# A change to a kernel

A Trainium2 kernel in Tile. Each change is traced through the code before it is run; then its result is given, and at the end why.

## The inputs

From the reference program:

~~~python
D_MODEL = 1024
BATCH = 1
SEQ = 512
DEPTH = 2
GRID_W = 64
CTX_LEN = 256
HEAD_DIM = 64
ATTN_WIDTH = D_MODEL // 2
ATTN_HEADS = ATTN_WIDTH // HEAD_DIM
KV_HEADS = ATTN_HEADS // 4
GQA_GROUP = ATTN_HEADS // KV_HEADS
Q_BLOCK = 128
ATTN_SCALE = HEAD_DIM ** -0.5
ROPE_THETA = 10000.0
ROPE_NF = HEAD_DIM // 4
DN_WIDTH = D_MODEL - ATTN_WIDTH
DN_DIM = 64
DN_HEADS = DN_WIDTH // DN_DIM
DN_SCALE = DN_DIM ** -0.5
CONV_K = 5
CHUNK = 64
N_GROUPS = 4
EXPERTS_PER_GROUP = 8
N_EXPERTS = N_GROUPS * EXPERTS_PER_GROUP
TOP_K = 2
EXPERT_FF = D_MODEL // 4
MOE_BLOCK = 128
EPS = 1e-6
PROJ_SIZES = (ATTN_WIDTH, KV_HEADS * HEAD_DIM, KV_HEADS * HEAD_DIM, 3 * DN_WIDTH, DN_WIDTH, 2 * DN_HEADS, 2 * DN_HEADS)
PROJ_DIM = sum(PROJ_SIZES)
SPLIT_IDX = tuple(int(v) for v in np.cumsum(PROJ_SIZES)[:-1])
kernel_name = "hybrid_gqa_gdn_hmoe_diffusion_trunk"
_drawn_inputs = setup_inputs
def setup_inputs(seed: int = 0) -> dict:
    key = jax.random.key(seed)
    ks = jax.random.split(key, 24)
    f32 = jnp.float32
    nrm = lambda k, shape, s: jax.random.normal(k, shape, f32) * s
    gain = lambda k, shape: 1.0 + 0.05 * jax.random.normal(k, shape, f32)
    dt = jnp.exp(jax.random.uniform(ks[10], (DEPTH, 2, DN_HEADS), f32, math.log(1e-3), math.log(1e-1)))
    return {
        "x": nrm(ks[0], (BATCH, SEQ, D_MODEL), 1.0),
        "c": nrm(ks[1], (BATCH, D_MODEL), 1.0),
        "ctx": nrm(ks[2], (BATCH, CTX_LEN, D_MODEL), 1.0),
        "c_ctx": nrm(ks[3], (D_MODEL,), 1.0),
        "ada_w": nrm(ks[4], (DEPTH, D_MODEL, 6 * D_MODEL), 0.5 * D_MODEL ** -0.5),
        "ada_b": nrm(ks[5], (DEPTH, 6 * D_MODEL), 0.01),
        "norm_mix_w": gain(ks[6], (DEPTH, D_MODEL)),
        "norm_ffn_w": gain(ks[7], (DEPTH, D_MODEL)),
        "w_in": nrm(ks[8], (DEPTH, D_MODEL, PROJ_DIM), D_MODEL ** -0.5),
        "q_norm_w": gain(ks[9], (DEPTH, HEAD_DIM)),
        "k_norm_w": gain(ks[11], (DEPTH, HEAD_DIM)),
        "conv_w": nrm(ks[12], (DEPTH, CONV_K, 3 * DN_WIDTH), CONV_K ** -0.5),
        "dn_A_log": jnp.log(jax.random.uniform(ks[13], (DEPTH, 2, DN_HEADS), f32, 1.0, 16.0)),
        "dn_dt_bias": dt + jnp.log(-jnp.expm1(-dt)),
        "dn_norm_w": gain(ks[14], (DEPTH, DN_DIM)),
        "w_out": nrm(ks[15], (DEPTH, D_MODEL, D_MODEL), D_MODEL ** -0.5),
        "rg_w": nrm(ks[16], (DEPTH, D_MODEL, N_GROUPS), D_MODEL ** -0.5),
        "rg_b": nrm(ks[17], (DEPTH, N_GROUPS), 0.01),
        "re_w": nrm(ks[18], (DEPTH, D_MODEL, N_EXPERTS), D_MODEL ** -0.5),
        "re_b": nrm(ks[19], (DEPTH, N_EXPERTS), 0.01),
        "w1": nrm(ks[20], (DEPTH, N_EXPERTS, D_MODEL, EXPERT_FF), D_MODEL ** -0.5),
        "w3": nrm(ks[21], (DEPTH, N_EXPERTS, D_MODEL, EXPERT_FF), D_MODEL ** -0.5),
        "w2": nrm(ks[22], (DEPTH, N_EXPERTS, EXPERT_FF, D_MODEL), EXPERT_FF ** -0.5),
        "final_norm_w": gain(ks[23], (D_MODEL,)),
    }
def setup_inputs(seed=0):
    import zlib
    import numpy as np
    out = dict(_drawn_inputs(seed))
    spreads = {}
    factors = {'ada_b': 3.284,
     'q_norm_w': 8.0,
     'k_norm_w': 8.0,
     'dn_norm_w': 3.62,
     'rg_b': 24.218,
     're_b': 5.218}
    for name, (base, spread) in spreads.items():
        noise = np.random.default_rng([zlib.crc32(name.encode()), seed]).standard_normal(out[name].shape)
        drawn = base * np.exp(spread * noise) if base else spread * noise
        out[name] = __import__('jax').numpy.asarray(drawn.astype(out[name].dtype))
    for name, factor in factors.items():
        out[name] = (out[name] * factor).astype(out[name].dtype)
    return out
~~~

## The kernel

This version passes the check below. Parts that the changes do not touch are left out, as marked.

~~~python
import math
from contextlib import ExitStack
import numpy as np
import concourse.bass as bass
import concourse.tile as tile
import concourse.bacc as bacc
from concourse import mybir
from concourse.bass_utils import run_bass_kernel_spmd
from concourse._compat import with_exitstack
F32 = mybir.dt.float32
F32R = mybir.dt.float32r
I32 = mybir.dt.int32
AF = mybir.ActivationFunctionType
OP = mybir.AluOpType
# ... lines 15 to 17 left out
P = 128
D = 1024
NT = 6
NCTX = 2
DEPTH = 2
NH = 8
HD = 64
# ... lines 25 to 33 left out
def const_table():
# ... lines 35 to 37 left out
    def put(name, a):
# ... lines 39 to 43 left out
        parts.append(a)
        off += a.shape[1]
    p = np.arange(P)
    put("ident", np.eye(P))
# ... lines 48 to 58 left out
    same = (p[:, None] // 64) == (p[None, :] // 64)
    put("same", same)
    put("cum0", same & (p[:, None] <= p[None, :]))
    put("cum1", same & (p[:, None] >= p[None, :]))
    hs = np.zeros((P, 2))
    hs[:64, 0] = 1.0
    hs[64:, 1] = 1.0
    put("half", hs)
    ind = np.zeros((P, 2, 64))
    ind[:64, 0] = 1.0
    ind[64:, 1] = 1.0
    put("ind", ind)
    put("id2", np.tile(np.eye(64), (2, 1)))
    put("quad", np.stack([(p // 32) % 2 == 0, (p // 32) % 2 == 1], 1).astype(np.float32))
    put("before", p[:, None] < p[None, :])
    put("ones", np.ones((P, P)))
    put("iota", np.broadcast_to(np.arange(P), (P, P)))
    put("tok", p[:, None] + 128 * np.arange(NT)[None, :])
    rows = 512 // 64
    n = np.arange(512)
    pos = np.stack([n // 64, n % 64], -1).astype(np.float32)
    inv = (np.float32(10000.0) ** (-np.arange(16, dtype=np.float32) / np.float32(16)))
    ang = pos[..., None] * inv.astype(np.float32)
    put("cos", np.cos(ang).reshape(4, P, 32).transpose(1, 0, 2))
    put("sin", np.sin(ang).reshape(4, P, 32).transpose(1, 0, 2))
    return np.ascontiguousarray(np.concatenate(parts, 1)), cols
# ... lines 85 to 92 stand in the diff
PAIRS = (((0, 0), (0, 1), (1, 0), (1, 1)), ((2, 0), (2, 1), (5, 0), (5, 1)), ((3, 0), (3, 1), (4, 0), (4, 1)))
TILE_ORDER = (0, 1, 3, 4, 2, 5)
def gc(t):
    return t * P + (4 if t >= NCTX else 0)
class Model:
    def __init__(self, ctx, tc, t):
        self.tc, self.nc, self.t = tc, tc.nc, t
        self.cp = ctx.enter_context(tc.tile_pool(name="const", bufs=1, side=L))
        self.ps = ctx.enter_context(tc.tile_pool(name="ps", bufs=1, space=PSUM))
        self.dr = ctx.enter_context(tc.tile_pool(name="dr", bufs=1, space=DRAM))
        cst = self.cp.tile([P, CST.shape[1]], F32, name="cst")
        self.nc.sync.dma_start(cst, t["cst"])
        self.C = {k: cst[:, o:o + n] for k, (o, n) in CCOL.items()}
        self.ident = self.C["ident"]
    def pool(self, name, side=R):
        return self.tc.tile_pool(name=name, bufs=1, side=side, reuse_waits="tile")
    def psA(self, name):
        return self.ps.tile([P, 512], F32, tag="a", bufs=3, name=name)
    def psC(self, name):
        return self.ps.tile([P, 512], F32, tag="c", bufs=3, name=name)
    def psS(self, name):
        return self.ps.tile([P, 1024], F32, tag="s", bufs=1, name=name)
    def rsq(self, pool, a, name):
        nc = self.nc
        n = a.shape[1]
# ... lines 118 to 120 left out
        for _ in range(3):
# ... lines 122 to 125 left out
    def bcast(self, pool, src, name, bufs=1):
# ... lines 127 to 130 left out
    def wload(self, pool, src, bufs, name, w=0):
        k, m = src.shape[1], src.shape[2]
        raw = pool.tile([P, w or k * m], F32, tag="raw", bufs=bufs, name=name)
        self.nc.sync.dma_start(raw[:, :k * m].rearrange("p (k m) -> p k m", k=k), src)
        return raw[:, :k * m].rearrange("p (k m) -> p k m", k=k)
    def mm3(self, ps, ah, al, bh, bl, nk, first=True, last=True):
        n = 0
        for k in range(nk):
            for a, b in ((ah, bh), (ah, bl), (al, bh)):
                self.nc.tensor.matmul(ps, a(k), b(k), start=(first and n == 0), stop=(last and n == 3 * nk - 1))
                n += 1
    def cond(self):
        nc, t = self.nc, self.t
        cc = self.cp.tile([P, 8, 2], F32, name="cc")
        nc.sync.dma_start(cc[:, :, 0], t["c"][0].rearrange("(p k) -> p k", k=8))
        nc.sync.dma_start(cc[:, :, 1], t["c_ctx"].rearrange("(p k) -> p k", k=8))
        th = self.cp.tile([P, 8, 2], F32, name="cth")
        nc.scalar.activation(th, cc, AF.Tanh, scale=0.5)
        nc.vector.tensor_scalar(cc, cc, 0.5, None, op0=OP.mult)
        sc = self.cp.tile([P, 8, 32], F32, name="scp")
        nc.vector.memset(sc, 0.0)
        nc.vector.scalar_tensor_tensor(sc[:, :, 0:2], th, 1.0, cc, op0=OP.add, op1=OP.mult)
        self.sc = sc
        self.md = [self.dr.tile([2, 6 * D], F32, name="md%d" % i) for i in range(DEPTH)]
    def ada_unit(self, i, c0, pool, bufs):
        nc, t = self.nc, self.t
# ... lines 157 to 170 stand in the diff
        nc.sync.dma_start(self.md[i][:, c0:c0 + UNIT], mo)
    def ada(self, i, ch, pool, bufs=3):
        for u in range(4):
            self.ada_unit(i, ch * D + u * UNIT, pool, bufs)
    def norm_mix(self, i, xsrc, pool, hpool):
        nc, t = self.nc, self.t
        nT = pool.tile([P, 8, NT * P], F32, name="nT", tag="nT", bufs=1)
        for (t0, t1) in ((0, 2), (2, 6)):
            xs = []
            for tt in range(t0, t1):
                x = pool.tile([P, D], F32, tag="xn", bufs=4, name="xn")
                nc.sync.dma_start(x, xsrc(tt))
                sq = pool.tile([P, D], F32, tag="sq", bufs=1, name="sq")
                ss = pool.tile([P, 1], F32, tag="ss", bufs=2, name="ss")
                nc.scalar.activation(sq, x, AF.Square, accum_out=ss)
                nc.vector.tensor_scalar(ss, ss, 1.0 / D, EPS, op0=OP.mult, op1=OP.add)
                r = self.rsq(pool, ss, "rx")
                nc.vector.tensor_scalar(x, x, r, None, op0=OP.mult)
                xs.append(x)
            n = (t1 - t0) * P
            for k in range(8):
                ps = self.psC("nps")
                for j, x in enumerate(xs):
                    nc.tensor.transpose(ps[:, j * P:(j + 1) * P], x.rearrange("p (q k) -> p k q", k=8)[:, k, :], self.ident)
                nc.scalar.activation(nT[:, k, t0 * P:t1 * P], ps[:, :n], AF.Copy)
# ... lines 196 to 204 left out
        hh = hpool.tile([P, 8, NT * P], F32R, name="hh")
        hl = hpool.tile([P, 8, NT * P], F32R, name="hl")
        for k in range(8):
            for v, (a, b) in ((1, (0, 256)), (0, (256, 768))):
                nc.vector.tensor_scalar(nT[:, k, a:b], nT[:, k, a:b], sw[:, v, k:k + 1], m[:, v, 0, k:k + 1], op0=OP.mult, op1=OP.add)
            nc.scalar.activation(hh[:, k, :], nT[:, k, :], AF.Copy)
            eng = nc.gpsimd if k % 3 == 2 else nc.vector
            eng.tensor_tensor(hl[:, k, :], nT[:, k, :], hh[:, k, :], op=OP.subtract)
        return hh, hl
    def mix_params(self, i, pool):
# ... lines 215 to 233 left out
        ab = pool.tile([P, 2, 16], F32, name="ab16", tag="ab16")
# ... lines 235 to 243 left out
        ps = self.psC("cw")
        nc.tensor.transpose(ps[:, :60], cr, self.ident[:60, :60])
        cw = pool.tile([P, 5, 12], F32, name="cw", tag="cw")
        nc.scalar.activation(cw, ps[:, :60], AF.Copy, scale=0.5)
        return dict(wqk=wqk, rc=rc, rs=rs, ab=ab, dw=dw, cw=cw)
    def wunit(self, i, c0, n, pool):
        nc = self.nc
        raw = self.wload(pool, self.t["w_in"][i].rearrange("(p k) n -> p k n", k=8)[:, :, c0:c0 + n], 1, "wraw", WU)
        hi = pool.tile([P, WU], F32R, tag="whi", bufs=2, name="wh")[:, :8 * n].rearrange("p (k n) -> p k n", k=8)
        lo = pool.tile([P, WU], F32R, tag="wlo", bufs=2, name="wl")[:, :8 * n].rearrange("p (k n) -> p k n", k=8)
        for h in range(2):
            ks = slice(4 * h, 4 * h + 4)
            nc.scalar.activation(hi[:, ks], raw[:, ks], AF.Copy)
            nc.gpsimd.tensor_tensor(lo[:, ks], raw[:, ks], hi[:, ks], op=OP.subtract)
        return hi, lo
    def proj_nat(self, hh, hl, wh, wl, n, tiles, evac):
        for tt in tiles:
            ps = self.psA("pn")
# ... lines 262 to 264 left out
    def proj_conv(self, i, hh, hl, wh, wl, cw, f, fl, dst, pool, bufs):
# ... lines 266 to 274 left out
        for a, b, o in segs:
            ps = self.psA("pt")
            self.mm3(ps[:, :b - a], lambda k: wh[:, k, wc], lambda k: wl[:, k, wc], lambda k: hh[:, k, a:b], lambda k: hl[:, k, a:b], 8)
            nc.scalar.activation(xin[:, o:o + b - a], ps[:, :b - a], AF.Copy)
# ... lines 279 to 284 left out
    def qk_unit(self, mp, j, g, nh, qt, pool):
        nc = self.nc
        T = NT - qt
        x = g[:, qt:, :nh * HD].rearrange("p t (h d) -> p t h d", d=HD)
        sq = pool.tile([P, NT, UNIT], F32, tag="qsq", bufs=1, name="qsq")
        s4 = sq[:, qt:, :nh * HD].rearrange("p t (h d) -> p t h d", d=HD)
        nc.scalar.activation(s4, x, AF.Square)
        ss = pool.tile([P, T, nh], F32, tag="qss%d" % (T * nh), bufs=1, name="qss")
        nc.vector.tensor_reduce(ss, s4, axis=AX.X, op=OP.add)
        sf = ss.rearrange("p t h -> p (t h)")
        nc.vector.tensor_scalar(sf, sf, 1.0 / HD, EPS, op0=OP.mult, op1=OP.add)
        r = self.rsq(pool, sf, "qr").rearrange("p (t h) -> p t h", t=T)
        nc.vector.tensor_tensor(x, x, r[:, :, :, None].to_broadcast([P, T, nh, HD]), op=OP.mult)
        for tt in range(qt, NCTX):
            xs = g[:, tt, :nh * HD].rearrange("p (h d) -> p h d", d=HD)
            nc.gpsimd.tensor_tensor(xs, xs, mp["wqk"][:, j, None, :].to_broadcast([P, nh, HD]), op=OP.mult)
        for tt in range(NCTX, NT):
            xs = g[:, tt, :nh * HD].rearrange("p (h d) -> p h d", d=HD)
            y = sq[:, tt, :nh * HD].rearrange("p (h d) -> p h d", d=HD)
            tab = lambda k: mp[k][:, j, tt - NCTX]
            for b in range(2):
                src = xs.rearrange("p h (a b f) -> p h a b f", a=2, b=2)[:, :, :, 1 - b, :]
                dst = y.rearrange("p h (a b f) -> p h a b f", a=2, b=2)[:, :, :, b, :]
                nc.vector.tensor_tensor(dst, src, tab("rs")[:, :, b, :][:, None, :, :].to_broadcast([P, nh, 2, 16]), op=OP.mult)
            nc.gpsimd.tensor_tensor(xs, xs, tab("rc").rearrange("p a b f -> p (a b f)")[:, None, :].to_broadcast([P, nh, HD]), op=OP.mult)
            nc.gpsimd.tensor_tensor(xs, xs, y, op=OP.add)
    def kv_stacks(self, qd, pool):
        nc = self.nc
# ... lines 313 to 324 stand in the diff
            n = b - a
            ps = self.psA("kt")
            for tt in range(t0, t1):
                nc.tensor.transpose(ps[:, (tt - t0) * P:(tt - t0 + 1) * P], x[:, tt, :], self.ident)
            for e in range(2):
                o, q = 64 * e, 64 * (1 - e)
                nc.scalar.activation(ka[o:o + 64, e, a:b], ps[o:o + 64, :n], AF.Copy)
                nc.scalar.activation(ka[q:q + 64, e, a:b], ps[o:o + 64, :n], AF.Copy)
                nc.vector.tensor_tensor(kb[o:o + 64, e, a:b], ps[o:o + 64, :n], ka[o:o + 64, e, a:b], op=OP.subtract)
                nc.vector.tensor_copy(kb[q:q + 64, e, a:b], kb[o:o + 64, e, a:b])
        return ka, kb, vs
    def attn_head(self, h, qs, st, nq, nk, full, pool):
        nc = self.nc
# ... lines 338 to 344 stand in the diff
            for a in range(0, K, 512):
                b = min(K, a + 512)
                nc.tensor.matmul(ps[:, a:b], qt, ka[:, g, a:b], start=True, stop=False)
# ... lines 348 to 375 stand in the diff
        nc.vector.tensor_tensor(full[o:o + 64, :n], pv[o:o + 64, :n], tmp[o:o + 64, :n], op=OP.add)
    def attn_pair(self, st, qd, atd, pr, q0, nq, nk, pool):
        nc = self.nc
        n = nq * P
        x = pool.tile([P, 4, P], F32, tag="ql", bufs=2, name="ql")
        nc.sync.dma_start(x[:, :nq], qd[:, q0:q0 + nq, pr * P:(pr + 1) * P])
        ps = self.psA("qt")
        for q in range(nq):
            nc.tensor.transpose(ps[:, q * P:(q + 1) * P], x[:, q, :], self.ident)
        qs = pool.tile([P, 2, 512], F32R, tag="qs", bufs=2, name="qs")
        for e in range(2):
            o, r = 64 * e, 64 * (1 - e)
            nc.scalar.activation(qs[o:o + 64, e, :n], ps[o:o + 64, :n], AF.Copy)
            nc.vector.tensor_tensor(qs[r:r + 64, e, :n], ps[o:o + 64, :n], qs[o:o + 64, e, :n], op=OP.subtract)
        full = pool.tile([P, 512], F32, tag="fu", bufs=1, name="fu")
        for e in range(2):
            yield from self.attn_head(2 * pr + e, qs[:, e], st, nq, nk, full, pool)
        nc.sync.dma_start(atd[:, pr, q0 * P:(q0 + nq) * P], full[:, :n])
    def delta_scalars(self, mp, ba, ss, sp, pool):
        nc = self.nc
        sh = [P, 2, NT, NH]
        nat = ba.rearrange("p t (b d h) -> p b d t h", b=2, d=2)
        beta = sp.tile(sh, F32, name="beta", tag="beta")
        gr = sp.tile(sh, F32, name="gr", tag="gr")
        tmp = pool.tile(sh, F32, name="dtmp", tag="dtmp")
        tmp2 = pool.tile(sh, F32, name="dtmp2", tag="dtmp2")
        for d in range(2):
            nc.scalar.activation(beta[:, d], nat[:, 0, d], AF.Tanh, scale=0.5)
            dtb = mp["ab"][:, 1, d * NH:(d + 1) * NH]
            nc.vector.tensor_tensor(gr[:, d], nat[:, 1, d], dtb[:, None, :].to_broadcast([P, NT, NH]), op=OP.add)
# ... lines 406 to 410 left out
        for d in range(2):
            na = mp["ab"][:, 0, d * NH:(d + 1) * NH]
            nc.vector.tensor_tensor(gr[:, d], gr[:, d], na[:, None, :].to_broadcast([P, NT, NH]), op=OP.mult)
        a = pool.tile([P, 2 * NT * NH], F32, name="ssa96", tag="ssa96")
        nc.vector.tensor_scalar(a, ss[:, :96], EPS, None, op0=OP.add)
        r = self.rsq(pool, a, "r96").rearrange("p (a t h) -> p a t h", a=2, t=NT)
        a = a.rearrange("p (a t h) -> p a t h", a=2, t=NT)
        fq = sp.tile([P, NT, NH], F32, name="fq", tag="fq")
        nc.vector.tensor_scalar(fq, r[:, 0], HD ** -0.5, None, op0=OP.mult)
        nk = sp.tile([P, NT, NH], F32, name="nk", tag="nk")
        nc.vector.tensor_tensor(nk, a[:, 1], r[:, 1], op=OP.mult)
        r2 = pool.tile([P, NT, NH], F32, name="r2", tag="r2")
# ... lines 423 to 425 left out
        pg = self.psC("pg")
        for d in range(2):
            nc.tensor.matmul(pg[:, d * 48:(d + 1) * 48], self.C["cum%d" % d], gr[:, d].rearrange("p t h -> p (t h)"), start=True, stop=True)
        nc.tensor.matmul(pg[:, 96:192], self.C["same"], gr.rearrange("p d t h -> p (d t h)"), start=True, stop=True)
        gcum = sp.tile(sh, F32, name="gcum", tag="gcum")
        flat = lambda x: x.rearrange("p d t h -> p (d t h)")
        nc.scalar.activation(flat(gcum), pg[:, :96], AF.Copy)
        nc.vector.tensor_tensor(flat(tmp), pg[:, 96:192], flat(gcum), op=OP.subtract)
        sc = sp.tile([P, 3, 2, NT, NH], F32, name="sct", tag="sct")
# ... lines 435 to 438 left out
        pe = self.psC("pe")
# ... lines 440 to 443 left out
        el = sp.tile([P, 2, 2, NT, 4], F32, name="el", tag="el")
        nc.scalar.activation(el.rearrange("p c d t r -> p (c d t r)"), pe[:, :96], AF.Exp)
        return dict(bp=beta, gr=gr, gcum=gcum, fq=fq, nk=nk, sc=sc, el=el)
    def delta_kk(self, tt, dT, need, pool):
        nc = self.nc
        res = []
        for src in ((1, 0) if need else (1,)):
            sb = pool.tile([P, 512], F32, tag="kk", bufs=2, name="kks")
            pp = [self.psC("kk%d" % e) for e in range(2)]
            for h in range(NH):
                e = h % 2
                r = 64 * e
                for c2 in range(2):
                    cc = gc(tt) + 64 * c2
                    nc.tensor.matmul(pp[e][64 * c2:64 * c2 + 64, (h // 2) * 64:(h // 2 + 1) * 64], dT[1][r:r + 64, h // 2, cc:cc + 64], dT[src][r:r + 64, h // 2, cc:cc + 64],
                                     start=True, stop=True, tile_position=(r, 64 * c2))
            for e in range(2):
                nc.scalar.activation(sb.rearrange("p (r e i) -> p e r i", e=2, i=64)[:, e], pp[e][:, :256].rearrange("p (r i) -> p r i", i=64), AF.Copy)
            res.append(sb)
        return res
    def delta_intra(self, tt, d, kk, sc, uo, ad, db, pool):
        nc = self.nc
        gx = pool.tile([P, NH, HD], F32, tag="gx", bufs=1, name="gx")
        nc.gpsimd.tensor_tensor(gx, sc["gr"][:, d, tt, :, None].to_broadcast([P, NH, HD]), self.C["run%d" % d][:, None, :].to_broadcast([P, NH, HD]), op=OP.mult)
        pg = self.psC("gb")
        nc.tensor.matmul(pg, self.C["same"], gx.rearrange("p h i -> p (h i)"), start=True, stop=True)
        dd = pool.tile([P, 512], F32, tag="dd", bufs=2, name="dd")
        d3 = dd.rearrange("p (h i) -> p h i", i=HD)
        nc.vector.tensor_tensor(d3, pg.rearrange("p (h i) -> p h i", i=HD), sc["gcum"][:, d, tt, :, None].to_broadcast([P, NH, HD]), op=OP.subtract)
        nc.vector.tensor_tensor(d3, d3, self.C["mask%d" % d][:, None, :].to_broadcast([P, NH, HD]), op=OP.min)
        nc.scalar.activation(dd, dd, AF.Exp)
        nc.gpsimd.tensor_tensor(d3, d3, sc["bp"][:, d, tt, :, None].to_broadcast([P, NH, HD]), op=OP.mult)
# ... lines 476 to 483 left out
        nc.scalar.activation(uo, u3[:, :, 32 * qb:32 * qb + 32], AF.Copy)
        ud = pool.tile([P, NH, 32], F32, tag="ud", bufs=2, name="ud")
        nc.scalar.activation(ud, u3[:, :, 0:32], AF.Copy, scale=self.C["quad"][:, 0:1])
        nc.vector.scalar_tensor_tensor(ud, u3[:, :, 32:64], self.C["quad"][:, 1:2], ud, op0=OP.mult, op1=OP.add)
        src = ud
        if d == 1:
            src = pool.tile([P, NH, 32], F32, tag="utr", bufs=1, name="utr")
            nc.vector.transpose(src, ud)
        nc.sync.dma_start(db.rearrange("h q j i -> (q j) h i"), src)
    def delta_subst(self, db, dy, pool):
# ... lines 494 to 499 left out
        for j in range(31):
# ... lines 501 to 504 left out
            nc.vector.tensor_tensor(Y[:, j + 1:32, 0:w], Y[:, j + 1:32, 0:w], T3, op=OP.subtract)
        nc.sync.dma_start(dy.rearrange("h q r c -> (h q) r c"), Y)
    def delta_merge(self, tt, d, dy, uo, xd, pool):
        nc = self.nc
        yt = pool.tile([P, NH, 32], F32, tag="yt", bufs=1, name="yt")
        yl = pool.tile([P, NH, 32], F32, tag="yl", bufs=2, name="yl")
# ... lines 511 to 513 left out
        x = pool.tile([P, NH, HD], F32, tag="xm", bufs=2, name="xm")
        for q in range(2):
            nc.scalar.activation(x[:, :, 32 * q:32 * q + 32], xb, AF.Copy, scale=self.C["quad"][:, q:q + 1])
# ... lines 517 to 519 left out
        ps = self.psC("mg1")
        for c2 in range(2):
            ra, rb = 32 * (2 * c2 + qa), 32 * (2 * c2 + qb)
            for h in range(NH):
                nc.tensor.matmul(ps[rb:rb + 32, h * 32:(h + 1) * 32], uo[ra:ra + 32, h, :], xt[ra:ra + 32, h, :], start=True, stop=True, tile_position=(ra, rb))
            nc.scalar.activation(g[rb:rb + 32, :], ps[rb:rb + 32, :256], AF.Copy, scale=-1.0)
        ps = self.psC("mg2")
        for c2 in range(2):
            ra, rb = 32 * (2 * c2 + qa), 32 * (2 * c2 + qb)
            for h in range(NH):
                nc.tensor.matmul(ps[ra:ra + 32, h * 32:(h + 1) * 32], g[rb:rb + 32, h * 32:(h + 1) * 32], xb[rb:rb + 32, h, :], start=True, stop=True, tile_position=(rb, ra))
            nc.scalar.activation(x[ra:ra + 32, :, cb], ps[ra:ra + 32, :256].rearrange("p (h i) -> p h i", h=NH), AF.Copy)
        nc.sync.dma_start(xd[tt, d], x.rearrange("p h i -> p (h i)"))
    def delta_nat(self, tt, dT, vd, need, pool):
        nc = self.nc
        res = []
        for j in ((1, 0) if need else (1,)):
            ps = self.psC("kn")
            for pr in range(4):
                nc.tensor.transpose(ps[:, pr * P:(pr + 1) * P], dT[j][:, pr, gc(tt):gc(tt) + P], self.ident)
            n = pool.tile([P, NH, HD], F32, tag="nt%d" % j, bufs=1, name="nat")
            nc.scalar.activation(n.rearrange("p h e -> p (h e)"), ps, AF.Copy)
            res.append(n)
        v = pool.tile([P, NH, HD], F32, tag="ntv", bufs=1, name="natv")
        nc.sync.dma_start(v.rearrange("p h e -> p (h e)"), vd[tt])
        return res[0], (res[1] if need else None), v
    def delta_wy(self, tt, d, nat, sc, xd, ad, o, first, need, pool):
        nc = self.nc
        kn, qn, vn = nat
        B = lambda a: a[:, :, None].to_broadcast([P, NH, HD])
        s = sc["sc"][:, :, d, tt]
        xa = pool.tile([P, NH, HD], F32, tag="xa", bufs=2, name="xa")
        nc.sync.dma_start(xa.rearrange("p h e -> p (h e)"), xd[tt, d])
        r2 = pool.tile([P, NH, 2, HD], F32, tag="r2", bufs=2, name="r2")
        if need:
            nc.sync.dma_start(r2[:, :, 1], ad[tt, d].rearrange("p (h e) -> p h e", e=HD))
        r1 = pool.tile([P, NH, 2, HD], F32, tag="r1", bufs=2, name="r1")
        nc.gpsimd.tensor_tensor(r1[:, :, 0], kn, B(s[:, 0]), op=OP.mult)
        nc.gpsimd.tensor_tensor(r1[:, :, 1], vn, B(sc["nk"][:, tt]), op=OP.mult)
        nc.gpsimd.tensor_tensor(r2[:, :, 0], kn, B(s[:, 2]), op=OP.mult)
        if need:
            qe = pool.tile([P, NH, HD], F32, tag="qe", bufs=2, name="qe")
            nc.gpsimd.tensor_tensor(qe, qn, B(s[:, 1]), op=OP.mult)
        ei = pool.tile([P, 2, 4, HD], F32, tag="ei", bufs=1, name="ei")
        for c2 in range(2):
            nc.gpsimd.tensor_tensor(ei[:, c2], self.C["id2"][:, None, :].to_broadcast([P, 4, HD]), sc["el"][:, c2, d, tt, :, None].to_broadcast([P, 4, HD]), op=OP.mult)
        z = pool.tile([P, NH, 2, HD], F32, tag="z", bufs=1, name="z")
        for q in range(2):
            ps = self.psC("z")
            for h in range(4 * q, 4 * q + 4):
                for c2 in range(2):
                    r = slice(64 * c2, 64 * c2 + 64)
                    nc.tensor.matmul(ps[r, (h % 4) * P:(h % 4 + 1) * P], xa[r, h, :], r1[r, h].rearrange("p a e -> p (a e)"), start=True, stop=True, tile_position=(64 * c2, 64 * c2))
            dst = z[:, 4 * q:4 * q + 4].rearrange("p h a e -> p (h a e)")
            if q:
                nc.vector.tensor_copy(dst, ps)
            else:
                nc.scalar.activation(dst, ps, AF.Copy)
        mt = pool.tile([P, 2, 4, HD], F32, tag="mt", bufs=MB, name="mt")
        nn = pool.tile([P, 2, 4, HD], F32, tag="nn", bufs=MB, name="nn")
        qq = pool.tile([P, 2, 4, HD], F32, tag="qq", bufs=MB, name="qq") if need else None
        def fan(name, w, lhs, rhs):
            ps = [self.psC(name + str(c2)) for c2 in range(2)]
            for h in range(NH):
                e = h % 2
                for c2 in range(2):
                    r = slice(64 * c2, 64 * c2 + 64)
                    nc.tensor.matmul(ps[c2][64 * e:64 * e + 64, (h // 2) * w:(h // 2 + 1) * w], lhs(r, h), rhs(r, h), start=True, stop=True, tile_position=(64 * c2, 64 * e))
            return [p[:, :4 * w].rearrange("p (r e) -> p r e", r=4) for p in ps]
        if need:
            pt = self.psC("qt")
            for pr in range(4):
                nc.tensor.transpose(pt[:, pr * P:(pr + 1) * P], qe[:, 2 * pr:2 * pr + 2].rearrange("p h e -> p (h e)"), self.ident)
            nc.scalar.activation(qq.rearrange("p c r e -> p r c e"), pt.rearrange("p (r c e) -> p r c e", r=4, c=2), AF.Copy)
# ... lines 594 to 600 left out
        pn = fan("nn", HD, lambda r, h: r2[r, h, 0], lambda r, h: z[r, h, 1])
        for c2 in range(2):
            nc.scalar.activation(nn[:, c2], pn[c2], AF.Copy)
        if need:
            po = self.psC("oi")
            for h in range(NH):
# ... lines 607 to 609 left out
            if first:
                nc.scalar.activation(o, po, AF.Copy)
# ... lines 612 to 614 left out
    def delta_state(self, s, S, sets, pool):
        nc = self.nc
        old = list(S)
        if any(x is not None for x in old):
            ps = self.psC("st").rearrange("p (d r e) -> p d r e", d=2, r=4)
# ... lines 620 to 632 left out
    def delta_out(self, d, st, qq, o):
        nc = self.nc
        o4 = o.rearrange("p (r e i) -> p r e i", r=4, e=2)
        ps = [self.psC("so%d" % e) for e in range(2)]
        for pr in range(4):
            for e in range(2):
                r = slice(64 * e, 64 * e + 64)
                for c2, S in st.items():
                    nc.tensor.matmul(ps[e][64 * c2:64 * c2 + 64, pr * HD:(pr + 1) * HD], qq[r, c2, pr], S[r, pr], start=True, stop=True, tile_position=(64 * e, 64 * c2))
        a, b = 64 * min(st), 64 * max(st) + 64
        for e in range(2):
            nc.vector.tensor_tensor(o4[a:b, :, e], o4[a:b, :, e], ps[e][a:b, :256].rearrange("p (r i) -> p r i", r=4), op=OP.add)
    def squares(self, f, x, ss, pool):
# ... lines 646 to 648 left out
        for tt in range(NT):
            c0 = (f // 4) * 48 + tt * 8 + (f % 4) * 2
            nc.tensor.matmul(ss[:, c0:c0 + 2], sq[:, gc(tt):gc(tt) + P], self.C["half"], start=True, stop=True)
    def value_rows(self, v, dst, pool):
        nc = self.nc
        r = pool.tile([P, NT, P], F32, tag="vr", bufs=1, name="vr")
        for a, b in ((0, 2), (2, 6)):
            ps = self.psC("vt")
            for tt in range(a, b):
                nc.tensor.transpose(ps[:, (tt - a) * P:(tt - a + 1) * P], v[:, gc(tt):gc(tt) + P], self.ident)
            nc.scalar.activation(r[:, a:b].rearrange("p t f -> p (t f)"), ps[:, :(b - a) * P], AF.Copy)
        nc.sync.dma_start(dst.rearrange("t p f -> p t f"), r)
    def delta_inverses(self, dT, sc, need, xd, ad, db, dy, pool):
        nc = self.nc
        us = {}
        def intra(b):
            for n, (tt, d) in enumerate(PAIRS[b]):
                if d == 0:
                    kk = self.delta_kk(tt, dT, need(tt), pool)
                us[tt, d] = pool.tile([P, NH, 32], F32, tag="uo", bufs=8, name="uo")
# ... lines 669 to 687 left out
    def mixed(self, tt, sc, atd, o, gd, pool):
# ... lines 689 to 692 left out
        nc.sync.dma_start(a, atd[:, :, tt * P:(tt + 1) * P])
        nc.scalar.activation(mh[:, 0:4], a, AF.Copy)
        nc.gpsimd.tensor_tensor(ml[:, 0:4], a, mh[:, 0:4], op=OP.subtract)
# ... lines 696 to 699 left out
        ss = pool.tile([P, NH], F32, tag="oss", bufs=2, name="oss")
# ... lines 701 to 708 left out
        nc.vector.tensor_tensor(o3, o3, r[:, :, None].to_broadcast([P, NH, HD]), op=OP.mult)
        nc.gpsimd.tensor_tensor(o, o, gw, op=OP.mult)
        ps = self.psC("ot")
        for k in range(4):
            nc.tensor.transpose(ps[:, k * P:(k + 1) * P], o[:, k * P:(k + 1) * P], self.ident)
        p3 = ps.rearrange("p (k n) -> p k n", k=4)
        nc.scalar.activation(mh[:, 4:8], p3, AF.Copy)
        nc.vector.tensor_tensor(ml[:, 4:8], p3, mh[:, 4:8], op=OP.subtract)
# ... lines 717 to 724 left out
    def wout_load(self, i, wp, pool):
# ... lines 726 to 728 left out
        for u in range(4):
            c = slice(u * UNIT, (u + 1) * UNIT)
            raw = self.wload(pool, t["w_out"][i].rearrange("(k p) n -> p k n", p=P)[:, :, c], 1, "oraw")
            nc.scalar.activation(hi[:, :, c], raw, AF.Copy)
            nc.gpsimd.tensor_tensor(lo[:, :, c], raw, hi[:, :, c], op=OP.subtract)
        return hi, lo
    def tail_tile(self, i, j, tt, sc, wo, xs, xsrc, vb, rw, rb, lg, atd, o, gd, h2d, pool):
        nc = self.nc
        mh, ml = self.mixed(tt, sc, atd, o[:, tt], gd, pool)
        x = xs[:, tt, :]
        nc.sync.dma_start(x, xsrc(tt))
        for n in range(2):
            c = slice(n * 512, (n + 1) * 512)
            ps = self.psA("po")
# ... lines 743 to 752 left out
        for q in range(2):
            ps = self.psC("h2t")
            for k in range(4):
                nc.tensor.transpose(ps[:, k * P:(k + 1) * P], h2.rearrange("p (q k) -> p k q", k=8)[:, 4 * q + k, :], self.ident)
            nc.scalar.activation(hT[:, 4 * q:4 * q + 4, :], ps.rearrange("p (k n) -> p k n", k=4), AF.Copy)
        ps = self.psC("lg")
# ... lines 759 to 761 left out
    def route(self, T, lg, rp, pool):
# ... lines 763 to 785 left out
        nc.vector.tensor_tensor(t4, gl, B(gm, 4), op=OP.subtract)
# ... lines 787 to 798 left out
        nc.vector.tensor_tensor(ex, es, B(m1, 8), op=OP.subtract)
# ... lines 800 to 809 left out
        pc = self.psC("pc")
        nc.tensor.matmul(pc[:, :T * 32], self.C["before"], Af, start=True, stop=True)
        pt = self.psC("ptot")
# ... lines 813 to 843 left out
        nc.gpsimd.tensor_tensor(obase, end, nov, op=OP.subtract)
# ... lines 845 to 858 left out
        nc.vector.tensor_tensor(ov, ov, eid, op=OP.subtract)
# ... lines 860 to 876 left out
        ptab = self.psA("ptab")
# ... lines 878 to 880 left out
        nc.scalar.activation(tb.rearrange("p z c -> p (z c)"), ptab[:, :3 * NC], AF.Copy)
# ... lines 882 to 904 left out
    def split(self, src, name, pool):
# ... lines 906 to 908 left out
        nc.scalar.activation(hi, src, AF.Copy)
        nc.vector.tensor_tensor(lo, src, hi, op=OP.subtract)
# ... lines 911 to 914 left out
    def expert(self, w13, w2, idx, wsl, xe, y2d, ntok, pool):
        nc = self.nc
        xh = pool.tile([P, 8, P], F32R, tag="xth", bufs=2, name="xth")
        xl = pool.tile([P, 8, P], F32R, tag="xtl", bufs=2, name="xtl")
        for q in range(2):
            ps = self.psC("xt")
            for k in range(4):
                nc.tensor.transpose(ps[:, k * P:(k + 1) * P], xe.rearrange("p (q k) -> p k q", k=8)[:, 4 * q + k, :], self.ident)
            p3 = ps.rearrange("p (k n) -> p k n", k=4)
            nc.scalar.activation(xh[:, 4 * q:4 * q + 4, :], p3, AF.Copy)
            nc.vector.tensor_tensor(xl[:, 4 * q:4 * q + 4, :], p3, xh[:, 4 * q:4 * q + 4, :], op=OP.subtract)
        pa = self.psA("pab")
        for q in range(2):
            hi, lo = self.split(w13[:, 4 * q:4 * q + 4, :].rearrange("p k n -> p (k n)"), "s13", pool)
            self.mm3(pa, lambda k: xh[:, 4 * q + k, :], lambda k: xl[:, 4 * q + k, :], lambda k: hi[:, k * 512:(k + 1) * 512], lambda k: lo[:, k * 512:(k + 1) * 512], 4,
# ... lines 930 to 934 left out
        ps = self.psC("gt")
        for j in range(2):
            nc.tensor.transpose(ps[:, j * P:(j + 1) * P], u.rearrange("p (q j) -> p j q", j=2)[:, j, :], self.ident)
        gh = pool.tile([P, 2, P], F32R, tag="gh", bufs=2, name="gh")
        gl = pool.tile([P, 2, P], F32R, tag="gl", bufs=2, name="gl")
        p3 = ps[:, :2 * P].rearrange("p (j n) -> p j n", j=2)
        nc.scalar.activation(gh, p3, AF.Copy)
        nc.vector.tensor_tensor(gl, p3, gh, op=OP.subtract)
        hi, lo = self.split(w2.rearrange("p j n -> p (j n)"), "s2", pool)
        y = pool.tile([P, D], F32, tag="ey", bufs=2, name="ey")
        py = self.psS("py")
# ... lines 946 to 949 left out
        nc.scalar.activation(y, py, AF.Copy, scale=wsl)
        nc.gpsimd.indirect_dma_start(out=y2d, out_offset=bass.IndirectOffsetOnAxis(ap=idx[:, 1, :], axis=0), in_=y, in_offset=None,
                                     bounds_check=2 * ntok - 1, oob_is_err=False)
    def experts(self, i, idx, wsl, eo, nb, h2d, y2d, ntok, xp):
        nc, tc = self.nc, self.tc
        xes = []
        for n in range(3):
            xe = xp.tile([P, D], F32, name="xe%d" % n, tag="xe%d" % n)
            nc.vector.memset(xe, 0.0)
            xes.append(xe)
# ... lines 960 to 977 left out
    def layer(self, i, xsrc, xpool, finish):
        nc, tc, t = self.nc, self.tc, self.t
        last = i == DEPTH - 1
        tiles = [tt for tt in TILE_ORDER if tt >= NCTX or not last]
# ... lines 982 to 986 left out
        vd, xd, ad = dr("vd", [NT, P, 512]), dr("xd", [NT, 2, P, 512]), dr("ad", [NT, 2, P, 512])
        db = [dr("db%d_" % b, [NH, 16, 32, 32]) for b in range(3)]
        dy = [dr("dy%d_" % b, [NH, 16, 32, 32]) for b in range(3)]
        qd, gd, atd = dr("qd", [P, NT, 768]), dr("gd", [P, NT, 512]), dr("atd", [P, 4, NT * P])
        h2d, y2d = dr("h2d", [ntok, D]), dr("y2d", [2 * ntok, D])
        with ExitStack() as lay:
# ... lines 993 to 996 left out
            with self.pool("hp") as hp:
# ... lines 998 to 1003 left out
                ba = scl.tile([P, NT, 32], F32, name="ba", tag="ba")
                dT = [mid.tile([P, 4, 772], F32, name="dT%d" % j, tag="dT%d" % j) for j in range(2)]
                with self.pool("pj") as wp:
                    def nat_unit(c0, n, pool):
                        wh, wl = self.wunit(i, c0, n, wp)
                        g = pool.tile([P, NT, UNIT], F32, tag="gev", bufs=2, name="gev")
                        def ev(tt, ps):
                            if c0 < 768:
                                nc.scalar.activation(g[:, tt], ps[:, :UNIT], AF.Copy)
                            elif need(tt):
                                self.gate(mp, ps, UNIT, g[:, tt])
                            if n > UNIT:
                                nc.scalar.activation(ba[:, tt, :], ps[:, UNIT:UNIT + 32], AF.Copy)
                        f0 = 0 if c0 in (512, 2560) else t0
                        self.proj_nat(hh, hl, wh, wl, n, range(f0, NT), ev)
                        if c0 < 512:
                            self.qk_unit(mp, 0, g, 4, t0, pool)
                            nc.sync.dma_start(qd[:, t0:, c0:c0 + UNIT], g[:, t0:])
                        elif c0 == 512:
                            self.qk_unit(mp, 1, g, 2, 0, pool)
                            nc.sync.dma_start(qd[:, :, c0:c0 + UNIT], g)
                        else:
                            nc.sync.dma_start(gd[:, t0:, c0 - 2304:c0 - 2304 + UNIT], g[:, t0:])
                    ss = self.psC("ss")
                    with self.pool("cv") as pool:
                        for u in (2, 3, 0, 1):
                            wh, wl = self.wunit(i, 768 + UNIT * u, UNIT, wp)
                            for fl in range(2):
                                f = 2 * u + fl
                                x = dT[f // 4][:, f % 4, :]
                                self.proj_conv(i, hh, hl, wh, wl, mp["cw"], f, fl, x, pool, 2)
                                self.squares(f, x, ss, pool)
                    with self.pool("q1", L) as p1:
                        with self.pool("nt") as pool:
                            nat_unit(2560, 288, pool)
                            sc = self.delta_scalars(mp, ba, ss, scl, p1)
                            self.delta_inverses(dT, sc, need, xd, ad, db, dy, p1)
                            for c0 in (512, 0, 256, 2304):
                                nat_unit(c0, UNIT, pool)
                        with self.pool("vc") as pool:
                            for u in (4, 5):
                                wh, wl = self.wunit(i, 768 + UNIT * u, UNIT, wp)
                                for fl in range(2):
                                    f = 2 * u + fl
                                    v = pool.tile([P, 772], F32, tag="vf", bufs=1, name="vf")
                                    self.proj_conv(i, hh, hl, wh, wl, mp["cw"], f, fl, v, pool, 1)
                                    self.value_rows(v, vd[:, :, (f - 8) * P:(f - 7) * P], pool)
            op = left.enter_context(self.pool("oo", L))
            o = op.tile([P, NT, 512], F32, name="o", tag="o")
            with self.pool("at") as pool:
# ... lines 1054 to 1069 stand in the diff
                        for tt, d in PAIRS[b]:
# ... lines 1071 to 1078 stand in the diff
                                if S[d] is not None:
                                    before[cs[d], d] = S[d]
                            if step < 11:
                                self.delta_state(step, S, sets, p2)
                            if step % 2:
                                for d in range(2):
                                    tt = cs[d] // 2
# ... lines 1086 to 1095 stand in the diff
                rw = pool.tile([P, 8, 36], F32, name="rw", tag="rw")
                nc.sync.dma_start(rw[:, :, 0:4], t["rg_w"][i].rearrange("(p k) n -> p k n", k=8))
                nc.sync.dma_start(rw[:, :, 4:36], t["re_w"][i].rearrange("(p k) n -> p k n", k=8))
                rb = pool.tile([P, 36], F32, name="rb", tag="rb")
                nc.sync.dma_start(rb[:, 0:4], t["rg_b"][i:i + 1, :].to_broadcast([P, 4]))
                nc.sync.dma_start(rb[:, 4:36], t["re_b"][i:i + 1, :].to_broadcast([P, 32]))
                lg = scl.tile([P, T, 36], F32, name="lg", tag="lg")
                vt = mid.tile([P, 4, 772], F32, name="vt", tag="dT0").rearrange("p a b -> p (a b)")
                vb, vnow = {nm: vt[:, n * D:(n + 1) * D] for n, nm in enumerate(("g2", "m3", "s4"))}, None
                for tt in tiles:
                    v = 1 if tt < NCTX else 0
                    if v != vnow:
                        vnow = v
                        for nm, ch in (("g2", 2), ("m3", 3), ("s4", 4)):
                            nc.sync.dma_start(vb[nm], self.md[i][v:v + 1, ch * D:(ch + 1) * D].to_broadcast([P, D]))
                        wf = self.bcast(pool, t["norm_ffn_w"][i:i + 1, :], "h2", bufs=2)
                        nc.vector.scalar_tensor_tensor(vb["s4"], vb["s4"], 1.0, wf, op0=OP.add, op1=OP.mult)
                    self.tail_tile(i, tt - t0, tt, sc, wo, xs, xsrc, vb, rw, rb, lg, atd, o, gd, h2d, pool)
            left.close()
            with self.pool("rp", L) as rp, self.pool("xp", R) as xp:
                idx, wsl, eo, nb = self.route(T, lg, rp, xp)
                self.experts(i, idx, wsl, eo, nb, h2d, y2d, ntok, xp)
        with self.pool("cb", L) as pool:
            g5 = {v: self.bcast(pool, self.md[i][v:v + 1, 5 * D:6 * D], "g5%d" % v) for v in ((0,) if last else (0, 1))}
            for tt in range(t0, NT):
                j = tt - t0
# ... lines 1122 to 1127 left out
    def run(self):
        nc, tc, t = self.nc, self.tc, self.t
        self.cond()
        xd = self.dr.tile([NT * P, D], F32, name="xd1")
        src0 = lambda tt: t["ctx"][0, tt * P:(tt + 1) * P, :] if tt < NCTX else t["x"][0, (tt - NCTX) * P:(tt - NCTX + 1) * P, :]
        src1 = lambda tt: xd[tt * P:(tt + 1) * P, :]
        sb = lambda st: (lambda: st.enter_context(self.pool("xs")))
# ... lines 1135 to 1142 left out
        with ExitStack() as st:
            self.layer(0, src0, sb(st), fin0)
        with ExitStack() as st:
            self.layer(1, src1, sb(st), fin1)
# ... lines 1147 to 1161 left out
~~~

## The check

Each version is built for the chip and then run in the instruction-level simulator with its race detector on. The run must end, and the outputs must be finite and agree with the reference within bounds. A version can fail by a data race, a semaphore race, a deadlock, NaN or inf, wrong values, a read of memory that it has not written, or a refusal by the build. The simulator fills memory that was never written with NaN and refuses most reads of bytes that still belong to an earlier tile. Tile gives a tile its slot at its first write; tiles of one tag take their slots in the order in which the code first writes them, while other ready work may be reordered; a deadlock over slots is found when the kernel is built.

## Change 1, to the kernel above

~~~diff
--- before.py
+++ after.py
@@ -85,8 +85,8 @@
 CST, CCOL = const_table()
 NOV = 12
 NC = NE + NOV
-MB = 6
-FILL = 5
+MB = 5
+FILL = 8
 L, R = "left", "right"
 D0 = list(range(12))
 D1 = [3, 2, 1, 0] + list(range(11, 3, -1))
@@ -157,14 +157,14 @@
         ab = pool.tile([2, UNIT], F32, tag="ab", bufs=1, name="ab")
         nc.sync.dma_start(ab, t["ada_b"][i:i + 1, c0:c0 + UNIT].to_broadcast([2, UNIT]))
         raw = self.wload(pool, t["ada_w"][i].rearrange("(p k) n -> p k n", k=8)[:, :, c0:c0 + UNIT], bufs, "araw")
-        ps = self.psA("aps")
+        ps = self.psC("aps")
         for r in range(2):
             for g in range(4):
                 k = 4 * r + g
                 nc.tensor.matmul(ps[32 * g:32 * g + 32, :UNIT], self.sc[:, k, :], raw[:, k, :], start=(r == 0), stop=(r == 1), tile_position=(0, 32 * g))
         s4 = pool.tile([P, UNIT], F32, tag="s4", bufs=2, name="s4")
         nc.scalar.activation(s4, ps[:, :UNIT], AF.Copy)
-        ps2 = self.psA("aps2")
+        ps2 = self.psC("aps2")
         nc.tensor.matmul(ps2[:2, :UNIT], self.C["sel2"], s4, start=True, stop=True)
         mo = pool.tile([2, UNIT], F32, tag="mo", bufs=1, name="mo")
         nc.vector.tensor_tensor(mo, ps2[:2, :UNIT], ab, op=OP.add)
@@ -313,12 +313,12 @@
         ka = pool.tile([P, 2, NT * P], F32R, name="ka", tag="ka")
         kb = pool.tile([P, 2, NT * P], F32R, name="kb", tag="kb")
         vs = pool.tile([P, NT, 2, P], F32R, name="vs", tag="vs")
-        v = pool.tile([P, NT, P], F32, tag="pp", bufs=5, name="vl")
+        v = pool.tile([P, NT, P], F32, tag="pp", bufs=3, name="vl")
         nc.sync.dma_start(v, qd[:, :, 640:768])
         v4 = v.rearrange("p t (g d) -> p t g d", g=2)
         nc.scalar.activation(vs[:, :, :, 0:HD], v4, AF.Copy)
         nc.gpsimd.tensor_tensor(vs[:, :, :, HD:P], v4, vs[:, :, :, 0:HD], op=OP.subtract)
-        x = pool.tile([P, NT, P], F32, tag="pp", bufs=5, name="xl")
+        x = pool.tile([P, NT, P], F32, tag="pp", bufs=3, name="xl")
         nc.sync.dma_start(x, qd[:, :, 512:640])
         for (t0, t1) in ((0, 2), (2, 6)):
             a, b = t0 * P, t1 * P
@@ -338,7 +338,9 @@
         ka, kb, vs = st
         g = h // 4
         K = nk * P
-        pn = []
+        n = nq * P
+        ph = pool.tile([P, 6, 512], F32R, tag="ph", bufs=1, name="ph")
+        pl = pool.tile([P, 6, 512], F32R, tag="pl", bufs=1, name="pl")
         for q in range(nq):
             ps = self.psS("sc")
             qt = qs[:, q * P:(q + 1) * P]
@@ -348,28 +350,24 @@
                 nc.tensor.matmul(ps[:, a:b], qt, kb[:, g, a:b], start=False, stop=True)
             mx = pool.tile([P, 1], F32, tag="mx", bufs=3, name="mx")
             nc.vector.tensor_reduce(mx, ps[:, :K], axis=AX.X, op=OP.max, negate=True)
-            p = pool.tile([P, NT * P], F32, tag="pp", bufs=5, name="pp")
+            p = pool.tile([P, NT * P], F32, tag="pp", bufs=3, name="pp")
             sm = pool.tile([P, 1], F32, tag="sm", bufs=3, name="sm")
             nc.scalar.activation(p[:, :K], ps[:, :K], AF.Exp, bias=mx, accum_out=sm)
             nc.vector.reciprocal(sm, sm)
             nc.scalar.activation(p[:, :K], p[:, :K], AF.Copy, scale=sm)
-            pn.append(p)
-            if q % 2:
-                yield
-        n = nq * P
+            for k0 in range(0, nk, 3):
+                k1 = min(nk, k0 + 3)
+                ps = self.psA("ptr")
+                for kt in range(k0, k1):
+                    nc.tensor.transpose(ps[:, (kt - k0) * P:(kt - k0 + 1) * P], p[:, kt * P:(kt + 1) * P], self.ident)
+                p3 = ps[:, :(k1 - k0) * P].rearrange("p (k n) -> p k n", n=P)
+                nc.scalar.activation(ph[:, k0:k1, q * P:(q + 1) * P], p3, AF.Copy)
+                nc.vector.tensor_tensor(pl[:, k0:k1, q * P:(q + 1) * P], p3, ph[:, k0:k1, q * P:(q + 1) * P], op=OP.subtract)
+            yield
         pv = self.psA("pv")
         for kt in range(nk):
-            ps = self.psA("ptr")
-            for q in range(nq):
-                nc.tensor.transpose(ps[:, q * P:(q + 1) * P], pn[q][:, kt * P:(kt + 1) * P], self.ident)
-            ph = pool.tile([P, 512], F32R, tag="ph", bufs=2, name="ph")
-            pl = pool.tile([P, 512], F32R, tag="pl", bufs=2, name="pl")
-            nc.scalar.activation(ph[:, :n], ps[:, :n], AF.Copy)
-            nc.vector.tensor_tensor(pl[:, :n], ps[:, :n], ph[:, :n], op=OP.subtract)
-            nc.tensor.matmul(pv[:, :n], vs[:, kt, g, :], ph[:, :n], start=(kt == 0), stop=False)
-            nc.tensor.matmul(pv[:, :n], vs[:, kt, g, :], pl[:, :n], start=False, stop=(kt == nk - 1))
-            if kt % 3 == 2:
-                yield
+            nc.tensor.matmul(pv[:, :n], vs[:, kt, g, :], ph[:, kt, :n], start=(kt == 0), stop=False)
+            nc.tensor.matmul(pv[:, :n], vs[:, kt, g, :], pl[:, kt, :n], start=False, stop=(kt == nk - 1))
         o = 64 * (h % 2)
         tmp = pool.tile([P, 512], F32, tag="pvt", bufs=1, name="pvt")
         nc.scalar.activation(tmp[o:o + 64, :n], pv[64 - o:128 - o, :n], AF.Copy)
@@ -1054,16 +1052,16 @@
                 st = self.kv_stacks(qd, pool)
                 work = ([(pr, 0, 2, 2) for pr in range(4)] if not last else []) + [(pr, 2, 4, 6) for pr in range(4)]
                 adas = [(i, c) for c in range(2 * D, 6 * D, UNIT)] + ([(i + 1, c) for c in range(0, 2 * D, UNIT)] if not last else [])
-                def filler():
-                    while work or adas:
-                        gen = self.attn_pair(st, qd, atd, *work.pop(0), pool) if work else (None,)
-                        for _ in gen:
-                            yield
-                        for _ in range(3):
-                            if adas:
-                                self.ada_unit(*adas.pop(0), pool, 1)
-                                yield
-                fill = filler()
+                def attention():
+                    for w in work:
+                        yield from self.attn_pair(st, qd, atd, *w, pool)
+                fill = attention()
+                def more(n, m):
+                    for _ in range(n):
+                        next(fill, None)
+                    for _ in range(m):
+                        if adas:
+                            self.ada_unit(*adas.pop(0), pool, 1)
                 with self.pool("q2", L) as p2:
                     S, sets, before, step = [None, None], {}, {}, 0
                     for b in range(3):
@@ -1071,8 +1069,7 @@
                             if d == 0:
                                 nat = self.delta_nat(tt, dT, vd, need(tt), p2)
                             sets[tt, d] = self.delta_wy(tt, d, nat, sc, xd, ad, o[:, tt], d == 0, need(tt), p2)
-                            for _ in range(FILL):
-                                next(fill, None)
+                            more(FILL, 2)
                         while step < 12 and all((od[step] // 2, d) in sets for d, od in ((0, D0), (1, D1))):
                             cs = (D0[step], D1[step])
                             for d in range(2):
@@ -1086,10 +1083,8 @@
                                     if need(tt):
                                         self.delta_out(d, {c % 2: before[c, d] for c in (2 * tt, 2 * tt + 1) if (c, d) in before}, sets[tt, d][2], o[:, tt])
                             step += 1
-                            next(fill, None)
                 ow = left.enter_context(self.pool("ow", L))
-                for _ in fill:
-                    pass
+                more(99, 99)
                 wo = self.wout_load(i, ow, ow)
             xs = xpool().tile([P, NT, D], F32, name="xs", tag="xs")
             with self.pool("op") as pool:
~~~

### Trace

1. The diff, hunk by hunk.
- `MB` 6 to 5: slots of tags `mt`, `nn`, `qq` in pool `q2`. `FILL` 5 to 8.
- `ada_unit`: `aps`, `aps2` move from PSUM tag `a` to tag `c` (3 slots).
- `kv_stacks`: tag `pp` from 5 slots to 3.
- `attn_head`: `ph`, `pl` become `[P, 6, 512]` F32R, one slot each, filled per query tile; `pv` is accumulated afterwards; one `yield` per q.
- `layer`: `filler` is replaced by `attention` and `more(n, m)`; the `next(fill)` in the step loop goes; `more(99, 99)` drains.

2. Does `MB = 5` hold the live sets? Each `delta_wy` writes one `mt`, one `nn`, and one `qq` if `need`. `D0 = 0..11`, `D1 = [3,2,1,0,11,...,4]`; chunk c belongs to tile c//2.
- b=0 makes (0,0),(0,1),(1,0),(1,1). Steps 0 to 3 run, using tiles 0,1 in both directions. Step 4 needs (2,0) and stops. All four sets have their readers traced.
- b=1 makes (2,0),(2,1),(5,0),(5,1). Steps 4,5 read (2,0) and (5,1). Step 6 needs (3,0). Still live: (2,1), read at D1 steps 10,11, and (5,0), read at D0 steps 10,11.
- b=2 makes (3,0),(3,1),(4,0),(4,1). Step 6 needs (3,0) and (4,1), so it is traced only after all four.

Live at step 6: (2,1),(5,0),(3,0),(3,1),(4,0),(4,1), six sets. This matches the old constant 6.

3. With five slots, which write waits, and on what? Tiles of a tag are first written in code order: (4,1) is the twelfth `mt`, and five earlier ones are unreleased. Release conditions, taking `delta_state(step, S, sets, p2)` as the reader of `sets[c//2, d]` (its matmul lines are left out):
- (3,0): read at steps 6,7 in direction 0. (4,0): steps 8,9. (3,1): steps 8,9 in direction 1. (2,1),(5,0): step 10.
- If the directions were independent, direction 0 could run steps 6,7 without (4,1), release (3,0), and (4,1) would take that slot.
- `delta_state` takes one tile for both: `ps = self.psC("st").rearrange("p (d r e) -> p d r e", d=2, r=4)`. The step 6 `st` tile holds both directions. Its direction 1 half needs set (4,1), so the `st` tile's own slot is not released before (4,1) exists.

4. Can direction 0 still finish steps 6 and 7 through tag `c`, whose first writes follow code order? All `psC` tiles of steps 6 and 7 come in code after those of `delta_wy(4,1)` and of the two `ada_unit` calls in `more(FILL, 2)`.
- In `delta_wy(4,1)`: `pt = self.psC("qt")` is evacuated by `nc.scalar.activation(qq.rearrange(...), pt...)`, the first write of `qq` (4,1). Tiles 2 to 5 all have `need`, so six `qq` are live against five slots. `qq` of (3,0) is freed by `delta_out` at step 7. `pt` therefore stays held: one slot of `c`.
- Lines 594 to 600 are left out; the writes of `mt` are not printed.
- `pn = fan("nn", ...)` takes two `c` tiles, evacuated by `nc.scalar.activation(nn[:, c2], pn[c2], AF.Copy)`, the first write of `nn` (4,1). That waits for an `nn` slot, freed at step 7 at the earliest. Both tiles stay held.
- `pt` and the two `pn` tiles fill all three slots of `bufs=3`. If the left-out lines take `c` tiles evacuated into `mt`, the slots fill earlier, with the same effect.
- The next `c` tile, `po = self.psC("oi")`, and after it `st` of step 6 and `so0`, `so1` of step 7, cannot get a slot. The `qq` slot needs `delta_out` at step 7, which needs `so%d` from `c`, which needs `pt` or `pn` released, which needs a `qq` or `nn` slot. The cycle is closed for `qq` by printed lines: the earliest `delta_out` among the five holders is step 7. For `nn`, its readers lie in the steps from 6 on, which are traced after `po`.

This is a deadlock over slots in b=2 of layer 0, independent of the schedule.

5. Space in pool `at`, per partition. `ph` and `pl`: old 2 × 2 × 2048 = 8192 bytes, new 2 × 12288 = 24576, so +16384. `pp`: 768 × 4 = 3072 a slot, −6144. Pool `q2`: three tags × 2048 (2·4·64·4) = −6144. Net +4096 bytes while `q2` is open, +10240 once `ow` is open instead. The total cannot be formed, as `wout_load` shapes and others are left out. `MB` was lowered in step with this growth, which suggests the budget is tight; a refusal is possible but not shown.

6. `pp` with three slots: `v` and `x` hold two and are released after the copies and transposes in `kv_stacks`. Each `p` is now read by its own transposes within the same q trip, so one or two are live. Closed by `p[:, kt * P:(kt + 1) * P]` sitting inside the q loop.

7. The new transposes. For nk=6: k0=0,3; columns 0 to 384 of a `ptr` bank, three transposes each. For nk=2: k0=0, k1=2, 256 columns. ScalarE copies `p3` to `ph[:, k0:k1, q*P:(q+1)*P]`, VectorE forms `pl` from one PSUM input and one SBUF input, both from partition 0. Over q = 0..nq−1 all of `ph[:, kt, :n]` for kt < nk is written before `pv` reads it. Rebinding `ps` to `ptr` is harmless, since each q trip starts with `ps = self.psS("sc")`. `pv` is an accumulation group in its own bank, `start=(kt == 0)` on the first matmul only.

8. Tag `a` across yields: `pv` is now taken and consumed with no `yield` between, and `ptr` likewise; nothing of `a` is held across interleaved work. `ph`, `pl` with one slot are held across yields, and the next head's first write waits for the `pv` matmuls traced earlier, which depend on nothing later.

9. `ada_unit` on tag `c`: `aps` is released by the copy to `s4`, `aps2` by the add into `mo`. Count: 16 + 8 = 24 units in layer 0, 12 calls × 2 = 24; 16 in layer 1. Attention yields: 4·2·2 + 4·2·4 = 48 against 96 calls; the call after the last yield runs the final `pv` and the store to `atd`. All are traced before the readers of `md` and `atd`.

10. Weighing. Steps 6 to 9 close. Step 5 leaves a possible space refusal that the printed lines do not establish. Steps 2 to 4 show six live sets against five slots, with the three `c` banks held by evacuations waiting on those slots. That cycle is certain on every schedule and should be found at build, so a deadlock is the forecast.

Verdict before the run: it deadlocks (chance of passing: 6 in 100).

### Result

The version deadlocked.

~~~text
DeadlockException: Deadlock detected!
Tile qq_7180 (needed by I-7186, InstActivation from kernel.py::591) is waiting for a slot of tag 'qq' (without tag= or offset=, a tile's tag is its name) of pool 'q2' (bufs=5); all of that tag's slots are held by qq_5935, qq_6336, qq_6735, qq_6878, qq_7037.
Tile ab_7267 (needed by I-7268, InstDMACopy from kernel.py::158) is waiting for a slot of tag 'ab' (without tag= or offset=, a tile's tag is its name) of pool 'at' (bufs=1); all of that tag's slots are held by ab_7247.
Tile araw_7269 (needed by I-7270, InstDMACopy from kernel.py::134) is waiting for a slot of tag 'raw' of pool 'at' (bufs=1); all of that tag's slots are held by araw_7249.
Tile nn0_7209 (needed by I-7211, InstMatmult from kernel.py::585) is waiting for a slot of tag 'c' of pool 'ps' (bufs=3); all of that tag's slots are held by mq0_7187, mq1_7188, qt_7181.
Tile mt_7178 (needed by I-7205, InstTensorTensor from kernel.py::596) is waiting for a slot of tag 'mt' (without tag= or offset=, a tile's tag is its name) of pool 'q2' (bufs=5); all of that tag's slots are held by mt_5933, mt_6334, mt_6733, mt_6876, mt_7035.
If the tiles on a line above must be live at the same time, raise bufs= for their tag or give some of them another tag.
  line 1153, in kernel: with tile.TileContext(nc) as tc:
~~~

## Trying a fix

Steps 2 to 4 found six live sets, five slots and `c` exhausted. In the message, qq_7180 and mt_7178 are set (4,1), facing five held slots each; qt_7181, mq0_7187 and mq1_7188 hold all of `c`, blocking nn0_7209. Six slots are required, so `MB = 6`; narrower attention buffers must repay the space weighed in step 5.

~~~diff
--- before.py
+++ after.py
@@ -86,5 +86,5 @@
 NOV = 12
 NC = NE + NOV
-MB = 5
+MB = 6
 FILL = 8
 L, R = "left", "right"
@@ -163,5 +163,5 @@
                 k = 4 * r + g
                 nc.tensor.matmul(ps[32 * g:32 * g + 32, :UNIT], self.sc[:, k, :], raw[:, k, :], start=(r == 0), stop=(r == 1), tile_position=(0, 32 * g))
-        s4 = pool.tile([P, UNIT], F32, tag="s4", bufs=2, name="s4")
+        s4 = pool.tile([P, UNIT], F32, tag="s4", bufs=1, name="s4")
         nc.scalar.activation(s4, ps[:, :UNIT], AF.Copy)
         ps2 = self.psC("aps2")
@@ -314,10 +314,10 @@
         kb = pool.tile([P, 2, NT * P], F32R, name="kb", tag="kb")
         vs = pool.tile([P, NT, 2, P], F32R, name="vs", tag="vs")
-        v = pool.tile([P, NT, P], F32, tag="pp", bufs=3, name="vl")
+        v = pool.tile([P, NT, P], F32, tag="pp", bufs=2, name="vl")
         nc.sync.dma_start(v, qd[:, :, 640:768])
         v4 = v.rearrange("p t (g d) -> p t g d", g=2)
         nc.scalar.activation(vs[:, :, :, 0:HD], v4, AF.Copy)
         nc.gpsimd.tensor_tensor(vs[:, :, :, HD:P], v4, vs[:, :, :, 0:HD], op=OP.subtract)
-        x = pool.tile([P, NT, P], F32, tag="pp", bufs=3, name="xl")
+        x = pool.tile([P, NT, P], F32, tag="pp", bufs=2, name="xl")
         nc.sync.dma_start(x, qd[:, :, 512:640])
         for (t0, t1) in ((0, 2), (2, 6)):
@@ -351,5 +351,5 @@
             mx = pool.tile([P, 1], F32, tag="mx", bufs=3, name="mx")
             nc.vector.tensor_reduce(mx, ps[:, :K], axis=AX.X, op=OP.max, negate=True)
-            p = pool.tile([P, NT * P], F32, tag="pp", bufs=3, name="pp")
+            p = pool.tile([P, NT * P], F32, tag="pp", bufs=2, name="pp")
             sm = pool.tile([P, 1], F32, tag="sm", bufs=3, name="sm")
             nc.scalar.activation(p[:, :K], ps[:, :K], AF.Exp, bias=mx, accum_out=sm)
@@ -376,10 +376,10 @@
         nc = self.nc
         n = nq * P
-        x = pool.tile([P, 4, P], F32, tag="ql", bufs=2, name="ql")
+        x = pool.tile([P, 4, P], F32, tag="ql", bufs=1, name="ql")
         nc.sync.dma_start(x[:, :nq], qd[:, q0:q0 + nq, pr * P:(pr + 1) * P])
         ps = self.psA("qt")
         for q in range(nq):
             nc.tensor.transpose(ps[:, q * P:(q + 1) * P], x[:, q, :], self.ident)
-        qs = pool.tile([P, 2, 512], F32R, tag="qs", bufs=2, name="qs")
+        qs = pool.tile([P, 2, 512], F32R, tag="qs", bufs=1, name="qs")
         for e in range(2):
             o, r = 64 * e, 64 * (1 - e)
~~~

Six slots cover the six live sets. Against the passing kernel, `at` gains 16384 bytes in `ph` and `pl` and gives back 9216 in `pp`, 2048 in `ql`, 4096 in `qs` and 1024 in `s4`: net zero, with `q2` or `ow` open. The single slots wait only for readers traced earlier; two `pp` slots hold `v` and `x`. A hidden second fault, perhaps `ada_unit` on tag `c`, is the remaining risk, so a pass is likely. Chance of passing: 87 in 100.

The patched version passed the check.

The run confirms that six slots remove the deadlock and that the pools fit; the patched version was not run on a chip. The patch cures the fault. It gives up overlap between neighbouring uses of `ql`, `qs` and `s4`, and one `pp` slot. "must repay the space" is unproven. `s4` belongs to `ada_unit`, so it is not one of the "attention buffers".

## Why change 1 failed

The rule that decides the case is given with the check: a tile gets its slot at its first write, and tiles of one tag are first written in code order. A tile of set (4,1) can take a slot only once the last reader of an older set's tile has run, and the readers that would free one are traced after (4,1) and need PSUM slots of their own. The passing kernel has the same lines, protected by `MB = 6`.

On a chip. The build stops while the instructions are being ordered, so no program exists and nothing reaches a chip.

The trace in hindsight. Steps 2 and 4 decided it: six live sets, five slots, `c` exhausted. Step 4 is false on the holders: "`pt` and the two `pn` tiles fill all three slots". Beside `pt`, the message names `mq0` and `mq1`, from left-out lines, and the first `pn` tile never got a slot, so "Both tiles stay held" is false too. The first `c` tile left without a slot is `nn0`, not `po`, and "closed for `qq` by printed lines" claims too much. Its caveat on the left-out lines covered the earlier filling of the slots.

Step 6 is incomplete for `v`, which the GpSimd subtract also reads. Step 3 rested on left-out `delta_state` lines, and step 5's tight budget was a guess. The build reported no space refusal. The patched version adds the sixth slots but gives back as much in `pool` `at` as `ph` and `pl` add there, so it does not show that the budget had room to spare.

To carry over. When a change lowers `bufs` for tiles that are read later in another order than they are written, count the tiles live at each first write. Where they exceed the slots, check whether the readers that would release one need anything that the blocked write holds back, such as a PSUM slot kept by its evacuation.
